# A change to a kernel

A Trainium2 kernel in raw Bass. Each change is traced through the code before it is run; then its result is given, and at the end why.

## The inputs

From the reference program:

~~~python
D_MODEL = 1024
BATCH = 1
SEQ = 128
DEPTH = 1
DEC_BATCH = 1
DEC_SEQ = 256
PAST_LEN = 128
GRID_W = 64
EPS = 1e-6
GLA_HEADS = 4
GLA_DK = 64
GLA_DV = 128
GLA_GATE_RANK = 16
GLA_GATE_NORM = 16.0
GLA_CHUNK = 32
GLA_KEY_W = GLA_HEADS * GLA_DK
GLA_VAL_W = GLA_HEADS * GLA_DV
MLA_HEADS = 4
Q_LORA = 256
KV_LORA = 128
NOPE_DIM = 64
ROPE_DIM = 32
V_DIM = 128
QK_DIM = NOPE_DIM + ROPE_DIM
MLA_OUT_W = MLA_HEADS * V_DIM
ROPE_THETA = 10000.0
ATTN_BLOCK = 128
MIX_W = GLA_VAL_W + MLA_OUT_W
IN_WIDTHS = (GLA_KEY_W, GLA_KEY_W, GLA_VAL_W, GLA_VAL_W, GLA_GATE_RANK, GLA_GATE_RANK, Q_LORA, KV_LORA, ROPE_DIM)
D_IN = sum(IN_WIDTHS)
N_EXPERTS = 64
TOP_K = 8
N_GROUPS = 8
TOPK_GROUPS = 4
D_EXPERT = 256
ROUTED_SCALE = 2.5
MOE_BLOCK = 128
kernel_name = 'hybrid_gla_mla_moe_diffusion_step'
~~~

The reference program's inputs, by name, type and shape:

~~~text
x_prompt: float32 [1, 128, 1024]
x_sample: float32 [1, 256, 1024]
c: float32 [1, 1024]
state_gla_fwd: float32 [1, 1, 4, 64, 128]
state_gla_bwd: float32 [1, 1, 4, 64, 128]
cache_mla_ckv: float32 [1, 1, 128, 128]
cache_mla_krope: float32 [1, 1, 128, 32]
c_ctx: float32 [1024]
w_ada: float32 [1, 1024, 6144]
b_ada: float32 [1, 6144]
g_norm1: float32 [1, 1024]
g_norm2: float32 [1, 1024]
w_in: float32 [1, 1024, 1984]
w_gk_fwd: float32 [1, 16, 256]
b_gk_fwd: float32 [1, 256]
w_gk_bwd: float32 [1, 16, 256]
b_gk_bwd: float32 [1, 256]
g_gla_out: float32 [1, 128]
g_q_lora: float32 [1, 256]
w_uq: float32 [1, 256, 384]
g_kv_lora: float32 [1, 128]
w_ukv: float32 [1, 128, 768]
g_qk_q: float32 [1, 96]
g_qk_k: float32 [1, 96]
w_out: float32 [1, 1024, 1024]
w_router: float32 [1, 1024, 64]
b_router: float32 [1, 64]
w_exp_gate: float32 [1, 64, 1024, 256]
w_exp_up: float32 [1, 64, 1024, 256]
w_exp_down: float32 [1, 64, 256, 1024]
w_sh_gate: float32 [1, 1024, 256]
w_sh_up: float32 [1, 1024, 256]
w_sh_down: float32 [1, 256, 1024]
~~~

## The kernel

This version passes the check below. Parts that the changes do not touch are left out, as marked.

~~~python
from contextlib import ExitStack
import numpy as np
import concourse.bass as bass
from concourse import mybir
F32 = mybir.dt.float32
F32R = mybir.dt.float32r
BF16 = mybir.dt.bfloat16
I32 = mybir.dt.int32
ALU = mybir.AluOpType
ACT = mybir.ActivationFunctionType
AX = mybir.AxisListType
P = 128
D = 1024
NC = D // P
NT = 3
TOK = NT * P
EPS = 1e-6
GH, GDK, GDV = 4, 64, 128
MH, NOPE, ROPE, VD = 4, 64, 32, 128
QK = NOPE + ROPE
QL, KL = 256, 128
NE, NG, TOPG, TOPK, DE = 64, 8, 4, 8, 256
SCALE_OUT = 2.5
# ... lines 24 to 27 left out
QTR = 32
QPU = P // QTR
PAIR = 2 * P
# ... lines 31 to 34 left out
UNITS = NUNIT + 2
# ... lines 36 to 38 left out
def shape_constants():
    i = np.arange(P)
    ident = np.eye(P, dtype=np.float32)
    before = (i[:, None] <= i[None, :]).astype(np.float32)
    after = (i[:, None] >= i[None, :]).astype(np.float32)
# ... lines 44 to 46 left out
    pos = np.arange(2 * P)
# ... lines 48 to 53 left out
    earlier = np.broadcast_to((np.arange(NG)[None, :] < np.arange(NG)[:, None]).reshape(1, NG * NG), (P, NG * NG))
# ... lines 55 to 92 left out
def build(nc, A, O):
    ctx = ExitStack()
    with ctx:
        base = (nc.sbuf_base + 63) // 64 * 64
        def at(name, off, shape, dt=F32):
            return nc.alloc_sbuf_tensor_at(name, shape, dt, offset=base + int(off * KB))
# ... lines 99 to 110 left out
        mixedT = at("mixedT", 22, [P, NC, TOK])
# ... lines 112 to 114 left out
        key = at("key", 58.875, [P, 4, MH, QK])
# ... lines 116 to 127 left out
        w_out = at("w_out", 124, [P, NC, D])
# ... lines 129 to 151 left out
        slotrow = keep[:, 3 * P:3 * P + PAIR]
# ... lines 153 to 157 left out
        def tc(n):
            return tconst[:, TCW[n][0]:TCW[n][0] + TCW[n][1]]
        def row(n):
            return rows[:, RW[n][0]:RW[n][0] + RW[n][1]]
# ... lines 162 to 189 left out
        sso, vo, ro, to = sm(NT, MH), sm(NT, MH), sm(NT, MH), sm(NT, MH)
# ... lines 191 to 196 left out
        names = ("consts_in x_in cols_in w_mla_in w_qk_in w_v_in w_g_in w_u_in cache_in state_in brow_in bank0_zero bank4_zero modrow_zero selc_ready "
                 "w_out_in silu_ready mod1_sb modT_done xn_ready h_ready xT_done xT_sb proj_done proj_sb "
                 "ada1_used misc_done misc_sb rn_in rn_ln rn_out cqn_ready ckv_ready gate_e gate_l gate_d "
# ... lines 200 to 202 left out
        S = {n: sem(n) for n in names}
        ada1_in = [sem(f"ada1_in{k}") for k in range(4)]
        ada2_in = [sem(f"ada2_in{k}") for k in range(2)]
        gt1 = at("gt1", 94, [P, 2, D])
        mul2 = at("mul2", 102, [P, 2, D])
        add2 = at("add2", 110, [P, 2, D])
# ... lines 209 to 215 stand in the diff
        h2h = at("h2h", 10, [P, NT, NC, P], F32R)
        h2l = at("h2l", 22, [P, NT, NC, P], F32R)
        w_shgu = at("w_shgu", 156, [P, 2, NC, DE])
        w_shd = at("w_shd", 174, [P, 2, D])
        sh_sil = at("sh_sil", 61, [P, DE])
        sh_a = [at(f"sh_a{t}", 58 + t, [P, DE]) for t in range(NT)]
        sh_aT = at("sh_aT", 74, [P, 2, P])
        acc = at("acc", 34, [P, NT, D])
        rt = at("rt", 190, [P, RT_W])
        rtb = at("rtb", 202, [P, 3 * NE + 2 * P + NE + 2], BF16)
        posq = at("posq", 5.5, [P, NT, UNITS * QPU])
# ... lines 227 to 230 left out
        raw_dn = [[at(f"raw_dn{k}{j}", 142 + 16 * k + 8 * j, [P, 2, D]) for j in range(2)] for k in range(2)]
        xs = at("xs", 46, [P, NC, PAIR])
        ys = at("ys", 54, [P, 2, D], F32R)
        pick = at("pick", 190, [P, NT, PAIR], F32R)
# ... lines 235 to 245 left out
        x1b = at("x1b", 10, [P, NT, D])
        gt2 = at("gt2", 22, [P, 2, D])
        x1_dram = nc.dram_tensor("x1_spill", [P, NT, D], F32, kind="Internal").ap()
        gt2_dram = nc.dram_tensor("gt2_spill", [2, D], F32, kind="Internal").ap()
# ... lines 250 to 260 left out
        score, select, weight, picked = (rtile(NT, NE) for _ in range(4))
        top2 = rtile(NT * NG, 8)
        gscore, grank, gmask = rtile(NT, NG), rtile(NT, NG), rtile(NT, NG)
        gcmp, gcmp2 = rtile(NT, NG, NG), rtile(NT, NG, NG)
        top8 = rtile(NT, 8)
        wsum = rtile(NT)
# ... lines 267 to 274 left out
        gslot, gtok, gtmp = sm(2), sm(2), sm(2, 2 * QPU)
        maskb = rtb[:, 0:3 * NE].rearrange("p (t e) -> p t e", e=NE)
        strictb, onesb = rtb[:, 3 * NE:3 * NE + P], rtb[:, 3 * NE + P:3 * NE + 2 * P]
# ... lines 278 to 284 stand in the diff
        S.update({n: sem(n) for n in names2})
        gu_in = [sem(f"gu_in{k}") for k in range(2)]
# ... lines 287 to 289 left out
        misc = (["ckvT"] + [f"z{k}" for k in range(4)] + ["cqT0", "cqT1"]
                + [f"kv{t}{n}" for t in range(4) for n in range(2)] + [f"qm{t}" for t in range(NT)]
                + [f"keyT{h}" for h in range(MH)] + [f"qryT{h}" for h in range(MH)]
# ... lines 293 to 300 stand in the diff
                + [f"b{v}{s}{n}" for v in range(3) for s in range(2) for n in range(2)] + ["q0", "q1"]
                + ["h00", "h01", "r0", "h10", "h11", "r1", "h20", "h21", "r2"])
        proj_no = {n: k for k, n in enumerate(proj)}
        NADA = 16
        def mbank(n, w=512):
            return ps[:, 5 + misc_no[n] % 3, 0:w]
        def pbank(n, w=512):
            return ps[:, proj_no[n] % 4, 0:w]
        combos = [(0, 0), (1, 0), (0, 1), (1, 2)]
        @block.sync
        def _(sp):
# ... lines 312 to 317 left out
            w_ada = rows_pc(A["w_ada"][0], 6 * D)
            for c in range(4):
                sp.dma_start(ada1[:, c, :], w_ada[:, c, 0:2 * D]).then_inc(ada1_in[c], 16)
# ... lines 321 to 324 left out
            for c in range(4, NC):
                sp.wait_ge(S["ada1_used"], c - 3)
                sp.dma_start(ada1[:, c - 4, :], w_ada[:, c, 0:2 * D]).then_inc(ada1_in[c - 4], 16)
# ... lines 328 to 336 left out
            bias = A["b_ada"][0:1, 2 * D:].rearrange("a (v n m) -> a v n m", n=2, m=512)
# ... lines 338 to 340 left out
            for k in range(NADA):
# ... lines 342 to 344 left out
                sp.dma_start(ada2[k % 2][:], w_ada[:, 2 * g:2 * g + 2, (2 + v) * D:(3 + v) * D]).then_inc(ada2_in[k % 2], 16)
                if k == 1:
                    sp.wait_ge(S["misc_done"], misc_no["z0"])
# ... lines 348 to 355 left out
            sp.wait_ge(S["misc_sb"], misc_no["U1"] + 1)
            for d, name in ((0, "new_fwd"), (1, "new_bwd")):
                sp.dma_start(O[name][0, 0].rearrange("(b h) k v -> (h k) b v", h=2), state1[:, d]).then_inc(S["out_done"], 16)
            sp.wait_ge(S["misc_done"], misc_no["o2"] + 1)
# ... lines 360 to 365 left out
            sp.dma_start(gt2_dram, gtrow[:]).then_inc(S["gt2_out"], 16)
# ... lines 367 to 379 left out
            def experts_of(unit):
                return [sp.value_load(jobs[0:1, bass.ds(unit * 2 + j, 1)] if not isinstance(unit, int)
                                      else jobs[0:1, unit * 2 + j:unit * 2 + j + 1], min_val=0, max_val=NE - 1) for j in range(2)]
            sp.wait_ge(S["gt2_out"], 16)
# ... lines 384 to 388 left out
            for t in range(NT):
                sp.wait_ge(S["x1_ready"], t + 1)
# ... lines 391 to 399 stand in the diff
            load_dn(1, second)
            sp.wait_ge(S["tables_ready"], 1)
# ... lines 402 to 411 left out
            sp.wait_ge(S["x1_out"], 16 * NT)
# ... lines 413 to 422 left out
        def _(pe):
            def mm(out, l, r, first, last):
                return nc.tensor.matmul(out, l, r, start=first, stop=last)
            def open_misc(n):
                k = misc_no[n]
                if k >= 3:
                    pe.wait_ge(S["misc_sb"], k - 2)
                return mbank(n)
            def open_proj(n):
# ... lines 432 to 434 left out
                return pbank(n)
# ... lines 436 to 514 left out
            pe.wait_ge(S["misc_sb"], misc_no["ckvT"] + 1)
# ... lines 516 to 520 left out
            pe.wait_ge(S["misc_sb"], misc_no["cqT1"] + 1)
# ... lines 522 to 546 left out
            pe.wait_ge(S["misc_sb"], misc_no["qryT3"] + 1)
# ... lines 548 to 565 left out
            def gla_out(t):
                pe.wait_ge(S["misc_sb"], misc_no[f"A{t}1"] + 1)
# ... lines 568 to 585 left out
            def prob_v(t):
                pe.wait_ge(S["misc_sb"], misc_no[f"p{t}T3"] + 1)
# ... lines 588 to 603 left out
            pe.wait_ge(S["misc_sb"], misc_no["kendT1"] + 1)
# ... lines 605 to 624 left out
            pe.wait_ge(S["misc_sb"], misc_no["p0T"] + 1)
            o = open_misc("pv0")
# ... lines 627 to 641 left out
            for v in range(3):
                for s in range(2):
                    for n in range(2):
                        o = open_proj(f"b{v}{s}{n}")
                        mm(o, selc[0:98, n, s:s + 1].to_broadcast([98, P]), modrow[0:98, v], True, True)\
# ... lines 647 to 650 left out
            def mixed_t(t):
                pe.wait_ge(S["mix_done"], t + 1)
                for n in range(2):
                    o = open_misc(f"mT{t}{n}")
# ... lines 655 to 666 stand in the diff
                for n in range(2):
                    o = open_proj(f"h{t}{n}")
                    for c in range(4):
                        last = nc.tensor.transpose(o[:, c * P:(c + 1) * P], h2[:, t, 4 * n + c::NC], ident)
# ... lines 671 to 678 left out
            def shared_up(t):
                pe.wait_ge(S["shgu_in"], 32)
                o = open_misc(f"sg{t}")
                for c in range(NC):
                    last = mm(o, h2T[:, c, t * P:(t + 1) * P], w_shgu[:, :, c, :], c == 0, c == NC - 1)
                last.then_inc(S["misc_done"], 1)
            def shared_down(t):
                pe.wait_ge(S["shd_in"], 16)
                pe.wait_ge(S["sh_a_ready"], t + 1)
                o = open_misc(f"sa{t}")
                for f in range(2):
                    last = nc.tensor.transpose(o[:, f * P:(f + 1) * P], sh_a[t][:, f::2], ident)
                last.then_inc(S["misc_done"], 1)
                pe.wait_ge(S["misc_sb"], misc_no[f"sa{t}"] + 1)
                for n in range(2):
                    o = open_misc(f"sd{t}{n}")
                    for f in range(2):
# ... lines 696 to 716 stand in the diff
            for t in range(NT):
                for b in range(t + 1):
                    last = mm(o[:, t * NE:(t + 1) * NE], strictb if b == t else onesb, maskb[:, b, :], b == 0, b == t)
            last.then_inc(S["misc_done"], 1)
            o = open_misc("key")
            for t in range(NT):
                mm(o[0:NE, 0:NE], slotsb, maskb[:, t, :], t == 0, False)
            mm(o[0:NE, 0:NE], ones[0:1, 0:NE], lc("minus")[0:1], False, True)
            for t in range(NT):
                mm(o[0:NE, NE:NE + 2], maskb[:, t, :], countb, t == 0, False)
            mm(o[0:NE, NE:NE + 2], lc("minus")[0:1], ident[0:1, 0:2], False, True).then_inc(S["misc_done"], 1)
            pe.wait_ge(S["misc_sb"], misc_no["pos"] + 1)
            for n, z in (("tabP", posp), ("tabG", weight)):
                o = open_misc(n)
                for t in range(NT):
                    last = nc.tensor.transpose(o[0:NE, t * P:(t + 1) * P], z[:, t, :], ident)
                last.then_inc(S["misc_done"], 1)
            pe.wait_ge(S["ownm_ready"], 1)
# ... lines 735 to 740 stand in the diff
                for t in range(NT):
                    last = mm(o[:, t * QMAIN:(t + 1) * QMAIN], z[0:NE, t, :], ownm[0:NE], True, True)
                last.then_inc(S["misc_done"], 1)
# ... lines 744 to 749 stand in the diff
            mm(o[0:1, NOVER:NOVER + 1], ntile[0:NE], ones[0:NE, 0:1], True, True).then_inc(S["misc_done"], 1)
            halves = owner[0:NE].unsqueeze(2).to_broadcast([NE, NOVER, 2])
            o = open_misc("overJ")
            for t in range(NT):
                w = o[:, t * QOVER:(t + 1) * QOVER].rearrange("p (j h) -> p j h", h=2)
                mm(w, poT[0:NE, t, :], halves, True, False)
                last = mm(w, ones[0:NE], offs[0:NE].unsqueeze(2).to_broadcast([NE, NOVER, 2]), False, True)
            last.then_inc(S["misc_done"], 1)
            o = open_misc("overK")
# ... lines 759 to 762 left out
            def gather(p, q):
                for cc in range(2):
                    for t in range(NT):
                        for h in (h2h, h2l):
                            last = mm(ps[:, 4 + q, cc * PAIR:(cc + 1) * PAIR], h[:, t, 2 * q + cc, :], pick[:, t, :],
                                      t == 0 and h is h2h, t == NT - 1 and h is h2l)
                last.then_inc(S["gather_done"], 1)
            def gate_slots(first):
                for k in range(2):
                    for t in range(NT):
                        g = gmov[:, t, first + k, :] if isinstance(first, int) else gmov[:, t, bass.ds(first + k, 1), :].rearrange("p a b -> p (a b)")
                        last = mm(ps[:, 3, PAIR + k * GCOL:PAIR + (k + 1) * GCOL], pick[:, t, k * P:(k + 1) * P], g, t == 0, t == NT - 1)
# ... lines 775 to 808 left out
            def scatter(p, half, ks):
# ... lines 810 to 812 left out
                for k in ks:
                    if half or k > 3:
                        pe.wait_ge(S["acc_done"], 6 * i + k - 3)
                    t, n = k // 2, k % 2
                    for z in range(2):
# ... lines 818 to 828 stand in the diff
            pe.wait_ge(S["pick_ready"], 1)
            for q in range(4):
# ... lines 831 to 834 left out
            def pair(p, wide):
# ... lines 836 to 844 left out
                pe.wait_ge(S["pick_ready"], p + 2)
# ... lines 846 to 857 left out
        def _(act):
            chain = [0]
            def own(i):
                chain[0] += 1
                i.then_inc(S["act_chain"], 1)
                act.wait_ge(S["act_chain"], chain[0])
            roots = [0]
            def root(v, t, r):
# ... lines 866 to 868 left out
                nc.scalar.activation(r, t, ACT.Exp, scale=-0.5).then_inc(S["rn_out"], 1)
            def take(n, out, w=512, rowsn=P, scale=None):
                act.wait_ge(S["proj_done"], proj_no[n] + 1)
                i = pbank(n, w)[0:rowsn]
                if scale is None:
# ... lines 874 to 879 stand in the diff
            for t in range(NT):
                i = nc.scalar.activation(sq[:, 0:D], x_sb[:, t, :], ACT.Square, accum_out=ss1[:, t:t + 1])
                own(i)
            act.sem_inc(S["rn_ln"], 1)
# ... lines 884 to 887 left out
            take("lr", lrT[:], TOK, 32)
            for t in range(NT):
                take(f"mla{t}", mla[:, t, :], QL + KL + ROPE)
# ... lines 891 to 894 left out
            act.sem_inc(S["rn_ln"], 1)
            root(v2, t2, r2)
            for k in range(4):
                take(f"qk{k}", qkT[:, k, :], TOK, P, GDK ** -0.5 if k < 2 else None)
            act.wait_ge(S["misc_sb"], misc_no["z3"] + 1)
            own(nc.scalar.activation(decay_p[:], decay_m[:], ACT.Abs))
            own(nc.scalar.activation(decay_p[:], decay_p[:], ACT.Exp, scale=-1.0))
            nc.scalar.activation(decay_p[:], decay_p[:], ACT.Ln, bias=1.0).then_inc(S["gate_l"], 1)
            take("v0", v_sb[:, 0, :])
            act.wait_ge(S["gate_d"], 1)
            nc.scalar.activation(gex, gsm, ACT.Exp, scale=1.0 / GATE_NORM).then_inc(S["decay_ready"], 1)
            nc.scalar.activation(decay_p[:], decay_m[:], ACT.Exp, scale=1.0 / GATE_NORM).then_inc(S["decay_ready"], 1)
            act.wait_ge(S["decay_ready"], 2)
            nc.scalar.activation(decay_m[:], decay_m[:], ACT.Exp, scale=-1.0 / GATE_NORM).then_inc(S["decay_ready"], 1)
            take("v1", v_sb[:, 1, :])
            root(vk, tk, rk)
            take("v2", v_sb[:, 2, :])
            root(vq, tq, rq)
            for t in range(NT):
                take(f"g{t}", g_sb[:, t, :])
            act.wait_ge(S["max_ready"], 1)
            for h in range(MH):
                i = nc.scalar.activation(prob0[:, h, :], pbank("s0")[:, h * P:(h + 1) * P], ACT.Exp,
# ... lines 918 to 920 left out
            act.sem_inc(S["proj_sb"], 1)
            for t in (1, 2):
                if t == 2:
                    act.wait_ge(S["misc_done"], misc_no["p1T3"] + 1)
                for h in range(MH):
                    act.wait_ge(S["max_ready"], 1 + (t - 1) * MH + h + 1)
                    nc.scalar.activation(prob[:, h, :], pbank(f"s{t}{h}", TOK), ACT.Exp,
# ... lines 928 to 930 left out
                    act.sem_inc(S["proj_sb"], 1)
                if t == 1:
                    act.wait_ge(S["misc_done"], misc_no["qm2"] + 1)
                    nc.scalar.activation(gexp[:], g_sb[:], ACT.Exp, scale=-1.0).then_inc(S["silu_g"], 1)
            root(vo, to, ro)
            for v in range(3):
                for s in range(2):
                    for n in range(2):
                        act.wait_ge(S["proj_done"], proj_no[f"b{v}{s}{n}"] + 1)
                        dst = (gt1, add2, mul2)[v][:, s, n * 512:(n + 1) * 512]
                        nc.scalar.activation(dst, pbank(f"b{v}{s}{n}"), ACT.Identity, bias=1.0 if v == 2 else 0.0)\
                            .then_inc(S["proj_sb"], 1)
            for n in range(2):
                take(f"q{n}", gtrow[:, n * 512:(n + 1) * 512], 512, 2)
            def norm2(t):
                act.wait_ge(S["x1_ready"], t + 1)
                nc.scalar.activation(sq3[:], x1[:, t], ACT.Square, accum_out=ss3[:, t:t + 1]).then_inc(S["sq_done"], 1)
                act.wait_ge(S["sq_done"], t + 1)
                root(v3[:, t:t + 1], t3[:, t:t + 1], r3[:, t:t + 1])
            def h2_take(t):
                for n in range(2):
                    act.wait_ge(S["proj_done"], proj_no[f"h{t}{n}"] + 1)
                    nc.scalar.copy(h2T[:, 4 * n:4 * n + 4, t * P:(t + 1) * P],
# ... lines 954 to 980 stand in the diff
                act.wait_ge(S["gated"], u + 1)
                nc.scalar.activation(sil[:], ps[:, 0, 0:DE], ACT.Silu).then_inc(S["silu_done"], 1)
# ... lines 983 to 993 left out
            def tokens(p, q):
                act.wait_ge(S["gather_done"], 4 * p + q + 1)
                nc.scalar.copy(xs[:, 2 * q:2 * q + 2, :].rearrange("p c s -> p (c s)"), ps[:, 4 + q, :]).then_inc(S["xs_act"], 1)
            act.wait_ge(S["shared_done"], 1)
            act.sem_inc(S["ast_ready"], 1)
            tokens(0, 0)
            tokens(0, 2)
            act.wait_ge(S["zeroed"], 2)
            n_pairs = act.value_load(jobs[0:1, NJOB:NJOB + 1], min_val=NMAIN // 2, max_val=NUNIT // 2)
            with act.Fori(0, n_pairs) as p:
# ... lines 1004 to 1013 left out
        def _(dve):
            V = nc.vector
            chain = [0]
            def own(i):
                chain[0] += 1
                i.then_inc(S["dve_chain"], 1)
                dve.wait_ge(S["dve_chain"], chain[0])
# ... lines 1021 to 1028 left out
            def take(n):
                dve.wait_ge(S["misc_done"], misc_no[n] + 1)
                return mbank(n)
            def freed(i):
                i.then_inc(S["misc_sb"], 1)
# ... lines 1034 to 1051 left out
            V.tensor_scalar(v1, ss1, 1.0 / D, EPS, ALU.mult, ALU.add).then_inc(S["rn_in"], 1)
# ... lines 1053 to 1109 left out
            V.tensor_copy(gsm[:, 2, :].unsqueeze(2), seg_p[:, :, P - 1:P]).then_inc(S["gate_e"], 1)
# ... lines 1111 to 1159 left out
            dve.sem_inc(S["key_ready"], 1)
            ada()
            qk_norm(qry, NT, ssq, vq, tq, rq, gqs[:], False)
            dve.sem_inc(S["qry_ready"], 1)
# ... lines 1164 to 1185 left out
            def gla_masks(t):
                if t:
                    dve.wait_ge(S["misc_done"], misc_no[f"o{t - 1}"] + 1)
# ... lines 1189 to 1196 left out
            def prob_take(t):
                if t == 2:
                    dve.wait_ge(S["misc_done"], misc_no["pv1"] + 1)
# ... lines 1200 to 1219 left out
            dve.wait_ge(S["misc_sb"], misc_no["U1"] + 1)
# ... lines 1221 to 1224 left out
            for d in range(2):
                near, far = (1, 2) if d == 0 else (2, 1)
                for b in range(2):
                    own(V.scalar_tensor_tensor(state1[:, 2 + d, b, :], state0[:, d, b, :], g(2, d, b, near), state1[:, 2 + d, b, :],
                                               ALU.mult, ALU.add))
                    for hh in range(2):
                        r = slice(hh * GDK, (hh + 1) * GDK)
# ... lines 1232 to 1234 left out
            i = take("p0T")
            freed(V.tensor_copy(prob0T[:].rearrange("p h q -> p (h q)"), i))
# ... lines 1237 to 1248 left out
            V.reciprocal(gexp[:], gexp[:]).then_inc(S["g1_ready"], 1)
# ... lines 1250 to 1254 left out
            dve.wait_ge(S["misc_sb"], misc_no["o2"] + 1)
            og = mixed[:, :, 0:512].rearrange("p t (h w) -> p t h w", h=GH)
            for t in range(NT):
                own(V.tensor_tensor(osq[:, 0:512], mixed[:, t, 0:512], mixed[:, t, 0:512], ALU.mult))
                own(V.tensor_reduce(sso[:, t, :], osq[:, 0:512].rearrange("p (h w) -> p h w", h=GH), AX.X, ALU.add))
# ... lines 1260 to 1262 left out
            for t in range(NT):
                own(V.tensor_tensor(og[:, t], og[:, t], ro[:, t, :].unsqueeze(2).to_broadcast([P, GH, GDV]), ALU.mult))
                V.tensor_tensor(mixed[:, t, 0:512], mixed[:, t, 0:512], g_sb[:, t, :], ALU.mult).then_inc(S["mix_done"], 1)
            ada(NADA)
            def mixed_take(t):
# ... lines 1268 to 1282 stand in the diff
                dve.wait_ge(S["sq_done"], t + 1)
                V.tensor_scalar(v3[:, t:t + 1], ss3[:, t:t + 1], 1.0 / D, EPS, ALU.mult, ALU.add).then_inc(S["rn_in"], 1)
                root(v3[:, t:t + 1], t3[:, t:t + 1], r)
                own(V.scalar_tensor_tensor(h2[:, t], x1[:, t], r, mul2[:, s], ALU.mult, ALU.mult))
                V.tensor_tensor(h2[:, t], h2[:, t], add2[:, s], ALU.add).then_inc(S["h2_ready"], 1)
# ... lines 1288 to 1290 left out
            residual(0)
            mixed_take(1)
            dve.wait_ge(S["mod_rows"], 1)
# ... lines 1294 to 1349 stand in the diff
            own(V.tensor_copy(ncol[0:NE], i[0:NE, NE:NE + 2]))
            freed(V.tensor_scalar(kcmp[0:NE], i[0:NE, 0:NE], ncol[0:NE, 0:1], None, ALU.is_gt))
            dve.wait_ge(S["misc_sb"], misc_no["key"] + 1)
            own(V.tensor_reduce(rank[0:NE], kcmp[0:NE], AX.X, ALU.add))
            V.tensor_scalar(ownm[0:NE], lc("rankof")[0:NE], rank[0:NE], None, ALU.is_equal).then_inc(S["ownm_ready"], 1)
            i = take("tabP")
            freed(V.tensor_copy(poT[0:NE].rearrange("p t j -> p (t j)"), i[0:NE, 0:TOK]))
            i = take("tabG")
            freed(V.tensor_copy(gaT[0:NE].rearrange("p t j -> p (t j)"), i[0:NE, 0:TOK]))
            i = take("tabR")
            freed(V.tensor_copy(jobs[0:1, 0:NE], i[0:1, 0:NE]))
            dve.wait_ge(S["misc_sb"], misc_no["tabR"] + 1)
            dve.sem_inc(S["jobs_ready"], 1)
            V.tensor_scalar(wide[0:NE], rank[0:NE], float(WIDE), float(QTR), ALU.is_lt, ALU.mult)
            own(V.tensor_scalar(narrow[0:NE], rank[0:NE], float(NE - WIDE), float(QTR), ALU.is_ge, ALU.mult))
            own(V.scalar_tensor_tensor(cap[0:NE], wide[0:NE], float(SLOT), narrow[0:NE], ALU.add, ALU.subtract))
            own(V.tensor_tensor(excess[0:NE], ncol[0:NE, 1:2], cap[0:NE], ALU.subtract))
# ... lines 1367 to 1372 stand in the diff
                                         off[:, :, 0:QMAIN].to_broadcast([P, NT, QMAIN]), ALU.add, ALU.subtract))
            def gates(i, a, b):
                i = i[:, 0:NT * (b - a) * QPU].rearrange("p (t u j) -> p t u j", t=NT, j=QPU)
# ... lines 1376 to 1381 stand in the diff
            ov = lc("over")[0:NE]
            own(V.tensor_tensor(end[0:NE], base[0:NE], ntile[0:NE], ALU.add))
            own(V.tensor_scalar(owner[0:NE], ov, base[0:NE], None, ALU.is_ge))
            own(V.tensor_scalar(owner2[0:NE], ov, end[0:NE], None, ALU.is_lt))
# ... lines 1386 to 1391 stand in the diff
            dve.wait_ge(S["misc_sb"], misc_no["overR"] + 1)
            own(V.tensor_reduce(pcount[0:1], pcmp[0:1], AX.X, ALU.add))
            own(V.tensor_scalar(jobs[0:1, NJOB:NJOB + 1], pcount[0:1], float(NMAIN // 2), None, ALU.add))
            i = take("overJ")
            V.memset(posq[:, :, QMAIN + QOVER:], -1.0)
            freed(V.scalar_tensor_tensor(posq[:, :, QMAIN:QMAIN + QOVER], i[:, 0:NT * QOVER].rearrange("p (t j) -> p t j", t=NT), -1.0,
                                         off[:, :, QMAIN:].to_broadcast([P, NT, QOVER]), ALU.add, ALU.subtract))
            V.memset(gmov[:, :, NUNIT:, :].bitcast(F32), 0.0)
            V.memset(gmov[:, :, 0:NUNIT, 2 * QPU + 1:].bitcast(F32), 0.0)
            V.tensor_copy(gmov[:, :, 0:NUNIT, 2 * QPU:2 * QPU + 1], number.unsqueeze(2).unsqueeze(3).to_broadcast([P, NT, NUNIT, 1]))
# ... lines 1402 to 1426 stand in the diff
                V.tensor_copy(gtok.unsqueeze(2), o[:, :, 2 * QPU:2 * QPU + 1])
                V.tensor_tensor(gtmp, o[:, :, 0:2 * QPU], mine.unsqueeze(1).to_broadcast([P, 2, 2 * QPU]), ALU.mult).then_inc(S["gtmp_ready"], 1)
                dve.wait_ge(S["gtmp_ready"], p + 1)
                V.tensor_reduce(gslot, gtmp, AX.X, ALU.add).then_inc(S["slots_done"], 1)
                dve.wait_ge(S["slots_done"], p + 1)
            def places(k):
                V.tensor_scalar(place[:, k, :], token, gtok[:, k:k + 1], None, ALU.is_equal).then_inc(S["place_ready"], 1)
# ... lines 1434 to 1442 left out
            def low_y(p, half):
                u = 2 * p + half
                for n in range(2):
                    dve.wait_ge(S["yh_done"], 2 * u + n + 1)
                    h = slice(n * 512, (n + 1) * 512)
                    V.tensor_tensor(ys[:, 1, h], ps[:, 1 + n, :], ys[:].bitcast(F32)[:, 0, h], ALU.subtract).then_inc(S["yl_done"], 1)
            def add_scattered(p, half):
                i = 2 * p + half
                for k in range(6):
                    dve.wait_ge(S["scat_done"], 6 * i + k + 1)
                    a = acc[:, k // 2, k % 2 * 512:(k % 2 + 1) * 512]
# ... lines 1454 to 1460 stand in the diff
            dve.sem_inc(S["place_ready"], 1)
            places(0)
            n_pairs = dve.value_load(jobs[0:1, NJOB:NJOB + 1], min_val=NMAIN // 2, max_val=NUNIT // 2)
            with dve.Fori(0, n_pairs) as p:
                dve.wait_ge(S["gates_done"], p + 1)
                picks(p + 1)
# ... lines 1467 to 1481 left out
            for t in range(NT):
                own(V.tensor_tensor(acc[:, t], acc[:, t], gt2[:, min(t, 1)], ALU.mult))
                V.tensor_tensor(x1b[:, t], x1b[:, t], acc[:, t], ALU.add).then_inc(S["y_ready"], 1)
        @block.gpsimd
        def _(pool):
            G = nc.gpsimd
            pool.wait_ge(S["ada1_used"], NC)
            G.memset(modrow[:], 0.0).then_inc(S["modrow_zero"], 1)
            pool.wait_ge(S["cache_in"], 32)
            pool.wait_ge(S["proj_sb"], proj_no["mla2"] + 1)
            for t in range(NT):
                i = G.tensor_copy(krope[:, t, :], mla[:, t, QL + KL:])
                i.then_inc(S["pool_chain"], 1)
            pool.wait_ge(S["pool_chain"], NT)
            for t in range(4):
                i = G.tensor_copy(key[:, t, :, NOPE:], krope[:, t, :].unsqueeze(1).to_broadcast([P, MH, ROPE]))
                i.then_inc(S["pool_chain"], 1)
            pool.wait_ge(S["pool_chain"], NT + 4)
            pool.sem_inc(S["krope_ready"], 1)
            pool.wait_ge(S["qe_ready"], 1)
            G.memset(stateP[:], 0.0).then_inc(S["zero_ready"], 1)
            pool.wait_ge(S["g1_ready"], 1)
            pool.wait_ge(S["proj_sb"], proj_no["g2"] + 1)
            G.tensor_tensor(g_sb[:], g_sb[:], gexp[:], ALU.mult).then_inc(S["pool_chain"], 1)
            pool.wait_ge(S["pool_chain"], NT + 5)
            gw = g_sb[:].rearrange("p t (h w) -> p (t h) w", h=GH)
            G.tensor_tensor(gw, gw, row("g_gla_out").unsqueeze(1).to_broadcast([P, NT * GH, GDV]), ALU.mult)\
                .then_inc(S["mix_ready"], 1)
# ... lines 1510 to 1521 stand in the diff
          "g_norm2", "w_in", "w_uq", "w_ukv", "w_out", "w_router", "w_exp_gate", "w_exp_up", "w_exp_down", "w_sh_gate",
          "w_sh_up", "w_sh_down")
def kernel(**inputs):
# ... lines 1525 to 1531 left out
    arrays["c_cols"] = _np.ascontiguousarray(_np.concatenate(
        [pc(a["c_ctx"]), pc(a["c"][0]), pc(a["g_norm1"][0]), pc(a["b_ada"][0, 0:D]), pc(a["b_ada"][0, D:2 * D]),
         a["b_gk_fwd"][0].reshape(2, P).T, a["b_gk_bwd"][0].reshape(2, P).T], 1))
    arrays["c_rows"] = _np.concatenate([a[n][0] for n in ("g_gla_out", "g_q_lora", "g_kv_lora", "g_qk_q", "g_qk_k",
                                                          "b_router")])[None]
# ... lines 1537 to 1552 left out
~~~

## The check

Each version is built for the chip and then run in the instruction-level simulator with its race detector on. The run must end, and the outputs must be finite and agree with the reference within bounds. A version can fail by a data race, a semaphore race, a deadlock, NaN or inf, wrong values, a read of memory that it has not written, or a refusal by the build. The simulator fills memory that was never written with NaN and refuses most reads of bytes that still belong to an earlier tile.

## Change 1, to the kernel above

~~~diff
--- before.py
+++ after.py
@@ -209,7 +209,7 @@
         xtmp = at("xtmp", 118, [P, D])
         w_router = at("w_router", 122, [P, NC, NE])
         x1 = at("x1", 46, [P, NT, D])
-        sq3 = at("sq3", 10, [P, D])
+        sq3 = at("sq3", 183, [P, D])
         g2row = at("g2row", 58, [P, D])
         h2 = at("h2", 34, [P, NT, D])
         h2T = at("h2T", 62, [P, NC, TOK])
@@ -278,7 +278,7 @@
         slotsb, countb = rtb[:, 3 * NE + 2 * P:4 * NE + 2 * P], rtb[:, 4 * NE + 2 * P:]
         ss3, v3, r3, t3 = sm(NT), sm(NT), sm(NT), sm(NT)
         names2 = ("x1_in w_router_in shgu_in shd_in g2_in late_in mod_rows gt2_out x1_out x1_ready sq_done h2_ready "
-                 "h2s_ready score_ready mask_ready cnt_sb ownm_ready owner_ready jobs_ready tables_ready sh_sil_ready sh_a_ready "
+                 "score_ready mask_ready cnt_sb ownm_ready owner_ready jobs_ready tables_ready sh_sil_ready sh_a_ready "
                  "h2h_ready h2l_ready shared_done zeroed tail_in y_ready y_out "
                  "pick_ready gtmp_ready gather_done xs_act xs_dve gates_done slots_done place_ready up_done silu_done gated "
                  "turned ast_ready y_done yh_done yl_done scat_done acc_done").split()
@@ -293,8 +293,8 @@
                 + ["A00", "A01", "kendT0", "kendT1", "U0", "U1", "p0T", "o0"] + [f"p1T{h}" for h in range(MH)]
                 + ["A10", "A11", "pv0", "pv1", "o1"] + [f"p2T{h}" for h in range(MH)] + ["A20", "A21", "pv2", "o2"]
                 + ["mT00", "mT01", "wo00", "wo01", "mT10", "mT11", "wo10", "wo11", "mT20", "mT21", "wo20", "wo21"]
-                + ["sg0", "sg1", "sg2", "pos", "key", "tabP", "tabG", "tabR", "tabJ", "tabK", "start", "overR", "overJ", "overK"]
-                + [f"{n}" for t in range(NT) for n in (f"sa{t}", f"sd{t}0", f"sd{t}1")])
+                + ["sg0", "sg1", "pos", "key", "tabP", "tabG", "tabR", "sg2", "tabJ", "tabK", "start", "sa0", "sd00", "sd01",
+                   "overR", "overJ", "overK", "sa1", "sd10", "sd11", "sa2", "sd20", "sd21"])
         misc_no = {n: k for k, n in enumerate(misc)}
         proj = (["lr"] + [f"mla{t}" for t in range(NT)] + [f"qk{k}" for k in range(4)] + [f"v{t}" for t in range(NT)]
                 + [f"g{t}" for t in range(NT)] + ["s0"] + [f"s{t}{h}" for t in (1, 2) for h in range(MH)]
@@ -391,9 +391,9 @@
                 sp.dma_start(x1_dram[:, t], x1[:, t]).then_inc(S["x1_out"], 16)
             sp.wait_ge(S["jobs_ready"], 1)
             sp.wait_ge(S["out_done"], 64)
-            sp.wait_ge(S["misc_done"], misc_no["sg2"] + 1)
             first = experts_of(0)
             load_gu(0, first)
+            sp.wait_ge(S["misc_done"], misc_no["sg2"] + 1)
             load_dn(0, first)
             second = experts_of(1)
             load_gu(1, second)
@@ -655,12 +655,14 @@
                     for c in range(4):
                         last = nc.tensor.transpose(o[:, c * P:(c + 1) * P], mixed[:, t, 4 * n + c::NC], ident)
                     last.then_inc(S["misc_done"], 1)
-            def out_proj(t):
-                pe.wait_ge(S["misc_sb"], misc_no[f"mT{t}1"] + 1)
-                for n in range(2):
-                    o = open_misc(f"wo{t}{n}")
-                    for c in range(NC):
-                        last = mm(o, mixedT[:, c, t * P:(t + 1) * P], w_out[:, c, n * 512:(n + 1) * 512], c == 0, c == NC - 1)
+            def out_half(t, n, cs=range(NC)):
+                if cs[0] == 0:
+                    pe.wait_ge(S["misc_sb"], misc_no[f"mT{t}1"] + 1)
+                    open_misc(f"wo{t}{n}")
+                o = mbank(f"wo{t}{n}")
+                for c in cs:
+                    last = mm(o, mixedT[:, c, t * P:(t + 1) * P], w_out[:, c, n * 512:(n + 1) * 512], c == 0, c == NC - 1)
+                if cs[-1] == NC - 1:
                     last.then_inc(S["misc_done"], 1)
             def h2_t(t):
                 pe.wait_ge(S["h2_ready"], t + 1)
@@ -696,21 +698,22 @@
                         last = mm(o, sh_aT[:, f, :], w_shd[:, f, n * 512:(n + 1) * 512], f == 0, f == 1)
                     last.then_inc(S["misc_done"], 1)
             pe.wait_ge(S["w_out_in"], 16)
-            mixed_t(0)
-            out_proj(0)
-            mixed_t(1)
-            out_proj(1)
+            for t in range(2):
+                mixed_t(t)
+                for n in range(2):
+                    out_half(t, n)
             mixed_t(2)
             h2_t(0)
+            out_half(2, 0)
             router(0)
-            out_proj(2)
             h2_t(1)
+            out_half(2, 1, range(NC // 2))
             router(1)
+            out_half(2, 1, range(NC // 2, NC))
             shared_up(0)
             h2_t(2)
             router(2)
             shared_up(1)
-            shared_up(2)
             pe.wait_ge(S["mask_ready"], 1)
             pe.wait_ge(S["late_in"], 16)
             o = open_misc("pos")
@@ -735,6 +738,7 @@
             o = open_misc("tabR")
             mm(o[0:1, 0:NE].rearrange("p (u j) -> p u j", j=2), lc("percol")[0:NE],
                ownm[0:NE].rearrange("e (u q) -> e u q", q=QPU)[:, :, 0::QPU - 1], True, True).then_inc(S["misc_done"], 1)
+            shared_up(2)
             pe.wait_ge(S["misc_sb"], misc_no["tabG"] + 1)
             for n, z in (("tabJ", poT), ("tabK", gaT)):
                 o = open_misc(n)
@@ -744,6 +748,7 @@
             pe.wait_ge(S["cnt_sb"], 1)
             o = open_misc("start")
             mm(o[0:NE, 0:1], strict[0:NE, 0:NE], ntile[0:NE], True, True).then_inc(S["misc_done"], 1)
+            shared_down(0)
             pe.wait_ge(S["owner_ready"], 1)
             o = open_misc("overR")
             mm(o[0:1, 0:NOVER], lc("percol")[0:NE], owner[0:NE], True, True)
@@ -818,11 +823,11 @@
                         last = mm(ps[:, 4 + (6 * half + k) % 4, :], place[:, 1 - half, t * P:(t + 1) * P],
                                   ys[:, z, n * 512:(n + 1) * 512], z == 0, z == 1)
                     last.then_inc(S["scat_done"], 1)
+            for t in (1, 2):
+                shared_down(t)
             pe.wait_ge(S["tables_ready"], 1)
             pe.wait_ge(S["proj_sb"], len(proj))
-            for t in range(NT):
-                shared_down(t)
-            pe.wait_ge(S["h2s_ready"], 1)
+            pe.wait_ge(S["h2l_ready"], NT)
             pe.wait_ge(S["misc_sb"], len(misc))
             pe.sem_inc(S["turned"], 1)
             pe.sem_inc(S["y_done"], 2)
@@ -874,6 +879,7 @@
                     nc.scalar.copy(out, i).then_inc(S["proj_sb"], 1)
                 else:
                     nc.scalar.mul(out, i, scale).then_inc(S["proj_sb"], 1)
+            nc.scalar.preload_act_table_set("natural_log_exp_and_others")
             act.wait_ge(S["cols_in"], 16)
             nc.scalar.activation(cexp, ccol, ACT.Exp, scale=-1.0).then_inc(S["silu_g"], 1)
             act.wait_ge(S["x_in"], 32)
@@ -954,27 +960,31 @@
                                    pbank(f"h{t}{n}").rearrange("p (c j) -> p c j", c=4)).then_inc(S["proj_sb"], 1)
             def scores_take(t):
                 act.wait_ge(S["proj_done"], proj_no[f"r{t}"] + 1)
-                nc.scalar.activation(score[:, t, :], pbank(f"r{t}", NE), ACT.Sigmoid).then_inc(S["score_ready"], 1)
+                nc.scalar.activation(score[:, t, :], pbank(f"r{t}", NE), ACT.Exp, scale=-1.0).then_inc(S["score_ready"], 1)
                 act.wait_ge(S["score_ready"], t + 1)
                 act.sem_inc(S["proj_sb"], 1)
-            norm2(0)
-            norm2(1)
-            h2_take(0)
-            act.wait_ge(S["misc_done"], misc_no["wo21"] + 1)
-            norm2(2)
-            scores_take(0)
-            h2_take(1)
-            scores_take(1)
-            h2_take(2)
-            scores_take(2)
-            act.wait_ge(S["misc_done"], misc_no["wo21"] + 1)
-            for t in range(NT):
+            def high_x(t):
                 nc.scalar.copy(h2h[:, t], h2[:, t].rearrange("p (j c) -> p c j", c=NC)).then_inc(S["h2h_ready"], 1)
-            for t in range(NT):
+            def shared_silu(t):
                 if t:
                     act.wait_ge(S["sh_a_ready"], t)
                 act.wait_ge(S["misc_done"], misc_no[f"sg{t}"] + 1)
                 nc.scalar.activation(sh_sil[:], mbank(f"sg{t}")[:, 0:DE], ACT.Silu).then_inc(S["sh_sil_ready"], 1)
+            norm2(0)
+            norm2(1)
+            h2_take(0)
+            scores_take(0)
+            h2_take(1)
+            scores_take(1)
+            high_x(0)
+            high_x(1)
+            norm2(2)
+            h2_take(2)
+            scores_take(2)
+            shared_silu(0)
+            shared_silu(1)
+            high_x(2)
+            shared_silu(2)
             def silu(p, half):
                 u = 2 * p + half
                 act.wait_ge(S["up_done"], u + 1)
@@ -1268,15 +1278,16 @@
                 for n in range(2):
                     i = take(f"mT{t}{n}").rearrange("p (c j) -> p c j", c=4)
                     freed(V.tensor_copy(mixedT[:, 4 * n:4 * n + 4, t * P:(t + 1) * P], i))
-            def residual(t):
+            def residual(t, ns=range(2)):
                 s = min(t, 1)
-                for n in range(2):
+                for n in ns:
                     h = slice(n * 512, (n + 1) * 512)
                     i = take(f"wo{t}{n}")
                     freed(V.tensor_tensor(xtmp[:, h], i, gt1[:, s, h], ALU.mult))
                     dve.wait_ge(S["misc_sb"], misc_no[f"wo{t}{n}"] + 1)
                     last = V.tensor_tensor(x1[:, t, h], x1[:, t, h], xtmp[:, h], ALU.add)
-                last.then_inc(S["x1_ready"], 1)
+                    if n:
+                        last.then_inc(S["x1_ready"], 1)
             def norm2(t):
                 s = min(t, 1)
                 r = r3[:, t:t + 1]
@@ -1294,56 +1305,74 @@
             norm2(0)
             residual(1)
             mixed_take(2)
+            def low_x(t):
+                dve.wait_ge(S["h2h_ready"], t + 1)
+                V.tensor_tensor(h2l[:, t], h2[:, t].rearrange("p (j c) -> p c j", c=NC), h2h[:].bitcast(F32)[:, t], ALU.subtract)\
+                    .then_inc(S["h2l_ready"], 1)
+            def route(a, b):
+                n = b - a
+                dve.wait_ge(S["score_ready"], b)
+                own(V.tensor_scalar(score[:, a:b], score[:, a:b], 1.0, None, ALU.add))
+                own(V.reciprocal(score[:, a:b], score[:, a:b]))
+                own(V.tensor_tensor(select[:, a:b], score[:, a:b], row("b_router").unsqueeze(1).to_broadcast([P, n, NE]), ALU.add))
+                for k in range(a * NG, b * NG):
+                    last = V.max(top2[:, k, :], select[:, k // NG, k % NG * 8:k % NG * 8 + 8])
+                own(last)
+                g = slice(a * NG, b * NG)
+                gs = gscore.rearrange("p t g -> p (t g)")[:, g]
+                own(V.tensor_tensor(gs.unsqueeze(2), top2[:, g, 0:1], top2[:, g, 1:2], ALU.add))
+                other = gscore[:, a:b].unsqueeze(2).to_broadcast([P, n, NG, NG])
+                self_ = gscore[:, a:b].unsqueeze(3).to_broadcast([P, n, NG, NG])
+                V.tensor_tensor(gcmp[:, a:b], other, self_, ALU.is_gt)
+                own(V.tensor_tensor(gcmp2[:, a:b], other, self_, ALU.is_equal))
+                tie = gcmp2[:, a:b].rearrange("p t g h -> p t (g h)")
+                own(V.tensor_tensor(tie, tie, tc("earlier").unsqueeze(1).to_broadcast([P, n, NG * NG]), ALU.mult))
+                own(V.tensor_tensor(gcmp[:, a:b], gcmp[:, a:b], gcmp2[:, a:b], ALU.add))
+                gr = grank.rearrange("p t g -> p (t g)")[:, g]
+                own(V.tensor_reduce(gr, gcmp[:, a:b].rearrange("p t g h -> p (t g) h"), AX.X, ALU.add))
+                gm = gmask.rearrange("p t g -> p (t g)")[:, g]
+                own(V.tensor_scalar(gm, gr, float(TOPG), 1.0, ALU.is_lt, ALU.subtract))
+                s3 = select[:, a:b].rearrange("p t (g e) -> p (t g) e", e=8)
+                own(V.scalar_tensor_tensor(s3, gm.unsqueeze(2).to_broadcast([P, n * NG, 8]), 1e30, s3, ALU.mult, ALU.add))
+                for t in range(a, b):
+                    last = V.max(top8[:, t, :], select[:, t, :])
+                own(last)
+                for t in range(a, b):
+                    last = V.match_replace(picked[:, t, :], top8[:, t, :], select[:, t, :], 2e30)
+                own(last)
+                own(V.tensor_scalar(picked[:, a:b], picked[:, a:b], 1e30, None, ALU.is_ge))
+                last = V.tensor_copy(maskb[:, a:b], picked[:, a:b])
+                if b == NT:
+                    last.then_inc(S["mask_ready"], 1)
+                else:
+                    own(last)
+                own(V.tensor_tensor(weight[:, a:b], score[:, a:b], picked[:, a:b], ALU.mult))
+                own(V.tensor_reduce(wsum[:, a:b], weight[:, a:b], AX.X, ALU.add))
+                own(V.reciprocal(wsum[:, a:b], wsum[:, a:b]))
+                own(V.scalar_tensor_tensor(weight[:, a:b], weight[:, a:b], SCALE_OUT,
+                                           wsum[:, a:b].unsqueeze(2).to_broadcast([P, n, NE]), ALU.mult, ALU.mult))
             norm2(1)
-            residual(2)
-            norm2(2)
-            dve.wait_ge(S["gt2_out"], 16)
+            residual(2, (0,))
             V.tensor_copy(strictb, strict)
             V.tensor_copy(onesb, ones)
             V.tensor_scalar(slotsb, ones[:, 0:NE], float(NE), None, ALU.mult)
             V.memset(countb[:, 0:1], float(NE))
             V.memset(countb[:, 1:2], 1.0)
+            route(0, 2)
+            residual(2, (1,))
+            norm2(2)
+            low_x(0)
+            low_x(1)
             dve.wait_ge(S["late_in"], 16)
-            dve.wait_ge(S["score_ready"], NT)
-            own(V.tensor_tensor(select, score, row("b_router").unsqueeze(1).to_broadcast([P, NT, NE]), ALU.add))
-            for k in range(NT * NG):
-                last = V.max(top2[:, k, :], select[:, k // NG, k % NG * 8:k % NG * 8 + 8])
-            own(last)
-            gs = gscore.rearrange("p t g -> p (t g)")
-            own(V.tensor_tensor(gs.unsqueeze(2), top2[:, :, 0:1], top2[:, :, 1:2], ALU.add))
-            other = gscore.unsqueeze(2).to_broadcast([P, NT, NG, NG])
-            self_ = gscore.unsqueeze(3).to_broadcast([P, NT, NG, NG])
-            V.tensor_tensor(gcmp, other, self_, ALU.is_gt)
-            own(V.tensor_tensor(gcmp2, other, self_, ALU.is_equal))
-            own(V.tensor_tensor(gcmp2.rearrange("p t g h -> p t (g h)"), gcmp2.rearrange("p t g h -> p t (g h)"),
-                                tc("earlier").unsqueeze(1).to_broadcast([P, NT, NG * NG]), ALU.mult))
-            own(V.tensor_tensor(gcmp, gcmp, gcmp2, ALU.add))
-            gr = grank.rearrange("p t g -> p (t g)")
-            own(V.tensor_reduce(gr, gcmp.rearrange("p t g h -> p (t g) h"), AX.X, ALU.add))
-            gm = gmask.rearrange("p t g -> p (t g)")
-            own(V.tensor_scalar(gm, gr, float(TOPG), 1.0, ALU.is_lt, ALU.subtract))
-            s3 = select.rearrange("p t (g e) -> p (t g) e", e=8)
-            own(V.scalar_tensor_tensor(s3, gm.unsqueeze(2).to_broadcast([P, NT * NG, 8]), 1e30, s3, ALU.mult, ALU.add))
-            for t in range(NT):
-                last = V.max(top8[:, t, :], select[:, t, :])
-            own(last)
-            for t in range(NT):
-                last = V.match_replace(picked[:, t, :], top8[:, t, :], select[:, t, :], 2e30)
-            own(last)
-            own(V.tensor_scalar(picked, picked, 1e30, None, ALU.is_ge))
-            V.tensor_copy(maskb, picked).then_inc(S["mask_ready"], 1)
-            own(V.tensor_tensor(weight, score, picked, ALU.mult))
-            own(V.tensor_reduce(wsum, weight, AX.X, ALU.add))
-            own(V.reciprocal(wsum, wsum))
-            own(V.scalar_tensor_tensor(weight, weight, SCALE_OUT, wsum.unsqueeze(2).to_broadcast([P, NT, NE]), ALU.mult, ALU.mult))
+            route(2, NT)
             def shared_act(t):
                 dve.wait_ge(S["sh_sil_ready"], t + 1)
                 i = take(f"sg{t}")
                 freed(V.tensor_tensor(sh_a[t][:], i[:, DE:], sh_sil[:], ALU.mult))
                 dve.wait_ge(S["misc_sb"], misc_no[f"sg{t}"] + 1)
                 dve.sem_inc(S["sh_a_ready"], 1)
-            for t in range(NT):
-                shared_act(t)
+            shared_act(0)
+            shared_act(1)
             i = take("pos")
             freed(V.scalar_tensor_tensor(posp, i[:, 0:NT * NE].rearrange("p (t e) -> p t e", t=NT), 1.0, picked, ALU.add, ALU.mult))
             i = take("key")
@@ -1367,6 +1396,7 @@
             own(V.tensor_scalar(cmpc[0:NE], lc("step")[0:NE], excess[0:NE], None, ALU.is_lt))
             V.tensor_reduce(ntile[0:NE], cmpc[0:NE], AX.X, ALU.add).then_inc(S["cnt_sb"], 1)
             dve.wait_ge(S["cnt_sb"], 1)
+            shared_act(2)
             i = take("tabJ")
             off = lc("qoff").unsqueeze(1)
             freed(V.scalar_tensor_tensor(posq[:, :, 0:QMAIN], i[:, 0:NT * QMAIN].rearrange("p (t j) -> p t j", t=NT), -1.0,
@@ -1376,6 +1406,14 @@
                 own(V.tensor_copy(gmov[:, :, a:b, 0:QPU], i))
                 freed(V.tensor_tensor(gmov[:, :, a:b, QPU:2 * QPU], i, gmov[:].bitcast(F32)[:, :, a:b, 0:QPU], ALU.subtract))
             gates(take("tabK"), 0, NMAIN)
+            def picks(p):
+                cols_ = posq[:, :, bass.ds(p * 2 * QPU, 2 * QPU)] if not isinstance(p, int) else posq[:, :, 0:2 * QPU]
+                V.tensor_tensor(pick[:].rearrange("p t (j s) -> p t j s", s=QTR),
+                                slotrow.rearrange("p (j s) -> p j s", s=QTR).unsqueeze(1).to_broadcast([P, NT, 2 * QPU, QTR]),
+                                cols_.unsqueeze(3).to_broadcast([P, NT, 2 * QPU, QTR]), ALU.is_equal).then_inc(S["pick_ready"], 1)
+            dve.wait_ge(S["misc_sb"], misc_no["tabK"] + 1)
+            picks(0)
+            low_x(2)
             i = take("start")
             freed(V.tensor_copy(base[0:NE], i[0:NE, 0:1]))
             dve.wait_ge(S["misc_sb"], misc_no["start"] + 1)
@@ -1386,6 +1424,15 @@
             own(V.tensor_tensor(owner[0:NE], owner[0:NE], owner2[0:NE], ALU.mult))
             own(V.tensor_scalar(offs[0:NE], ov, base[0:NE], -float(SLOT), ALU.subtract, ALU.mult))
             V.scalar_tensor_tensor(offs[0:NE], offs[0:NE], cap[0:NE], owner[0:NE], ALU.subtract, ALU.mult).then_inc(S["owner_ready"], 1)
+            def shared_out(t):
+                i = take(f"sa{t}")
+                if t:
+                    dve.wait_ge(S["misc_done"], misc_no[f"sd{t - 1}1"] + 1)
+                freed(V.tensor_copy(sh_aT[:].rearrange("p f j -> p (f j)"), i[:, 0:2 * P]))
+                for n in range(2):
+                    i = take(f"sd{t}{n}")
+                    freed(V.tensor_copy(acc[:, t, n * 512:(n + 1) * 512], i))
+            shared_out(0)
             i = take("overR")
             own(V.tensor_copy(jobs[0:1, NE:NJOB], i[0:1, 0:NOVER]))
             freed(V.tensor_scalar(pcmp[0:1], lc("four")[0:1], i[0:1, NOVER:NOVER + 1], None, ALU.is_lt))
@@ -1402,25 +1449,13 @@
             gates(take("overK"), NMAIN, NUNIT)
             dve.wait_ge(S["misc_sb"], misc_no["overK"] + 1)
             dve.sem_inc(S["tables_ready"], 1)
-            dve.wait_ge(S["h2s_ready"], 1)
-            for t in range(NT):
-                i = take(f"sa{t}")
-                if t:
-                    dve.wait_ge(S["misc_done"], misc_no[f"sd{t - 1}1"] + 1)
-                freed(V.tensor_copy(sh_aT[:].rearrange("p f j -> p (f j)"), i[:, 0:2 * P]))
-                for n in range(2):
-                    i = take(f"sd{t}{n}")
-                    freed(V.tensor_copy(acc[:, t, n * 512:(n + 1) * 512], i))
+            shared_out(1)
+            shared_out(2)
             dve.wait_ge(S["misc_sb"], len(misc))
             dve.sem_inc(S["shared_done"], 1)
             dve.wait_ge(S["x1_out"], 16 * NT)
             V.memset(place[:].bitcast(F32), 0.0).then_inc(S["zeroed"], 1)
             V.memset(ys[:].bitcast(F32), 0.0).then_inc(S["zeroed"], 1)
-            def picks(p):
-                cols_ = posq[:, :, bass.ds(p * 2 * QPU, 2 * QPU)] if not isinstance(p, int) else posq[:, :, 0:2 * QPU]
-                V.tensor_tensor(pick[:].rearrange("p t (j s) -> p t j s", s=QTR),
-                                slotrow.rearrange("p (j s) -> p j s", s=QTR).unsqueeze(1).to_broadcast([P, NT, 2 * QPU, QTR]),
-                                cols_.unsqueeze(3).to_broadcast([P, NT, 2 * QPU, QTR]), ALU.is_equal).then_inc(S["pick_ready"], 1)
             def gate_slots(p):
                 dve.wait_ge(S["gates_done"], p + 1)
                 o = ps[:, 3, PAIR:PAIR + 2 * GCOL].rearrange("p (k g) -> p k g", k=2)
@@ -1454,7 +1489,6 @@
                     V.tensor_tensor(a, a, ps[:, 4 + (6 * half + k) % 4, :], ALU.add).then_inc(S["acc_done"], 1)
             dve.sem_inc(S["gated"], 1)
             dve.sem_inc(S["yl_done"], 2)
-            picks(0)
             tokens(0, 1)
             tokens(0, 3)
             gate_slots(0)
@@ -1510,12 +1544,6 @@
             pool.wait_ge(S["proj_sb"], proj_no["b211"] + 1)
             pool.wait_ge(S["g2_in"], 16)
             G.tensor_tensor(mul2[:], mul2[:], g2row[:].unsqueeze(1).to_broadcast([P, 2, D]), ALU.mult).then_inc(S["mod_rows"], 1)
-            for t in range(NT):
-                pool.wait_ge(S["h2h_ready"], t + 1)
-                G.tensor_tensor(h2l[:, t], h2[:, t].rearrange("p (j c) -> p c j", c=NC), h2h[:].bitcast(F32)[:, t], ALU.subtract)\
-                    .then_inc(S["h2l_ready"], 1)
-            pool.wait_ge(S["h2l_ready"], NT)
-            pool.sem_inc(S["h2s_ready"], 1)
 _OUTS = [("y_prompt", (1, P, D)), ("y_sample", (1, 2 * P, D)), ("new_fwd", (1, 1, GH, GDK, GDV)),
          ("new_bwd", (1, 1, GH, GDK, GDV)), ("new_ckv", (1, 1, P, KL)), ("new_krope", (1, 1, P, ROPE))]
 _WHOLE = ("x_prompt", "x_sample", "state_gla_fwd", "state_gla_bwd", "cache_mla_ckv", "cache_mla_krope", "w_ada", "b_ada",
~~~

### Trace

1. Hunks in order.
- `sq3` moves from offset 10 to 183 (183 to 187 KB).
- `h2s_ready` is dropped.
- `misc` is reordered: `sg2` after `tabR`, `sa0/sd00/sd01` after `start`; `mbank` is `5 + misc_no % 3`.
- SP: the `sg2` wait moves below `load_gu(0, first)`.
- PE: `out_half` splits `wo21` around `router(1)`; `shared_up(2)` and `shared_down(t)` move; the wait on `h2s_ready` becomes `h2l_ready >= NT`.
- ACT: table preload; `Sigmoid` becomes `Exp(-x)`; `high_x` and `shared_silu` are reordered; both waits on `wo21` go.
- DVE: `residual` by halves, `low_x` comes from Pool, `route(a, b)`, the `gt2_out` wait goes, `picks(0)` and `shared_out` move earlier.
- Pool: the `h2l` block and its waits go.

2. `misc` order. With mT00 = k: wo00 k+2, wo01 k+3, mT10 k+4, wo11 k+7, mT20 k+8, mT21 k+9, wo20 k+10, wo21 k+11, sg0 k+12. PE issues wo20, wo21, sg0, sg1, pos, key, tabP, tabG, tabR, sg2, tabJ, tabK, start, sa0, sd00, sd01, overR, overJ, overK, sa1 to sd21. DVE frees them in that same sequence. Both match the list.

3. Split group. `out_half(2, 1, range(4))` opens with `c == 0`; the second half has c = 4..7, `stop` at 7, one increment. Between them `router(1)` is read by ACT through `pbank`, banks 0 to 3, while wo21 lies in 5 to 7. The group keeps its written-bits.

4. `h2l` (22 to 34) lies over `mixedT` (22 to 34). `low_x(0)` follows `residual(2, (1,))`, whose `take("wo21")` waits for the last matmul that reads `mixedT`. That wait orders the overwrite.

5. `h2h` (10 to 22) and `sq3`. `sq3` left offset 10, so `norm2(2)` after `high_x(0)` does not clobber `h2h[:, 0]`. At 183 it sits above `w_shd` (174 to 182) and below `rt` (190). `high_x(0)` follows `scores_take(1)`, so it is behind `h2_ready >= 2` through `h2_t(1)` and `proj_done`. The offset of `mixed` is left out; `mixed_t(2)`, its last printed PE reader, precedes `router(1)` on PE in any case.

6. `acc` (34 to 46) lies over `h2` (34 to 46). `shared_out(0)` writes `acc[:, 0]` = `h2[:, 0]`. Readers: `h2_t(0)` on PE, before sd00; `high_x(0)`, waited by `low_x(0)`; `low_x(0)` itself on DVE, whose completion is followed by many `own` waits in `route(2, NT)`. For t = 2, `low_x(2)` waits `h2h_ready >= 3` and precedes `shared_out(2)`, with `own` waits between. Each overwrite comes after its readers.

7. `sh_aT` (74 to 75) starts where `h2T` (62 to 74) ends. `sh_sil` (61) is reused under `sh_a_ready >= t`. `shared_silu(1)` needs `shared_act(0)`, which DVE reaches after `route(2, NT)`, which needs `scores_take(2)`, issued earlier on ACT. No cycle there. `shared_silu(2)` needs sg2, opened at `misc_sb >= no(tabP)+1`, freed by DVE before `shared_act(2)`.

8. Cycle check around `route(0, 2)`. It waits `score_ready >= 2`. PE `router(1)` needs `h2_t(1)` (`h2_ready >= 2`, from `norm2(1)`, earlier on DVE) and the opening of wo21 at `misc_sb >= k+9`, given by `mixed_take(2)`. ACT `norm2(2)` now comes after `scores_take(1)` and waits `x1_ready >= 3` from `residual(2, (1,))`. All are met in turn.

9. `score_ready >= 2`: ACT waits `score_ready >= t + 1` after each increment, so the count names one instruction. `1/(1 + exp(-x))` is the sigmoid. The name `natural_log_exp_and_others` is a set listed in the Trainium skill, "ScalarE: Activation LUTs"; on `preload_act_table_set` the Trainium skill does not say.

10. The removed `dve.wait_ge(S["gt2_out"], 16)`. It stood directly before `V.tensor_copy(strictb, strict)`, the first write to `rtb` (202) and ahead of all `rt` writes by DVE. The increment comes from `sp.dma_start(gt2_dram, gtrow[:])`. Does `gtrow` share bytes with `rt` or `rtb`? Its allocation is left out. After the change no printed DVE line waits on `gt2_out`. An indirect order would need an SP DMA issued after `sp.wait_ge(S["gt2_out"], 16)` (line 383) that DVE depends on; lines 384 to 388 are left out. ACT writes `score` in `rt` with no such wait in the old code either, behind `router(t)`, whose waits are left out. This stays open on the printed lines.

11. `late_in`. In the old code `dve.wait_ge(S["late_in"], 16)` preceded the whole routing block. Now `route(0, 2)` runs before it and only `route(2, NT)` after it. What does `route` read that a DMA writes? `row("b_router")` from `rows`, whose siblings `g_gla_out` and `g_qk_q` are used long before, and `tc("earlier")` from `tconst`. Late tables go through a different accessor, `lc(...)`, first read by DVE at `lc("rankof")`, which is after the wait. The DMAs behind `tconst` and `late_in` are left out, so no race is shown from this move.

12. `pick` (190 KB, 3 x 256 x 4 = 3072 bytes, so 190 to 193) lies over the start of `rt`. The first `rtile` line printed gives `score, select, weight, picked`, 768 bytes each, 3072 together; lines 250 to 260 may place others first. `picks(0)` used to run after `shared_done`. Now it runs after `misc_sb >= no(tabK)+1`. Readers of those four: `weight` by the PE transposes of tabG, done before DVE took tabG; `picked` by the `pos` step on DVE; `score` and `select` inside `route`. All finish before tabK is freed. If `posp`, `poT` or `gaT` sat there instead, `overJ` reads `poT` later; their places are left out.

13. `picks(0)` reads `posq[:, :, 0:8]`, written by the `freed` tabJ instruction; `misc_sb >= no(tabK)+1` covers it. `pick_ready` still rises once before the loop.

14. `load_gu(0, first)` now issues behind `jobs_ready` only, before sg2 completes. `shared_up(2)` reads `h2T` (62 to 74) and `w_shgu` (156 to 172). `raw_dn[0]` spans 142 to 158, overlaps `w_shgu`, and keeps the sg2 wait. The gate/up buffers are left out. `raw_dn[1]` spans 158 to 174, clear of `w_shd` and `sq3`.

15. PE tail. `shared_down(1)` and `(2)` now precede the `tables_ready` wait. sa1 opens at `misc_sb >= no(overR)+1`, in overR's bank; the `sh_aT` rewrite waits `misc_done` of `sd{t-1}1`. The gather reads `h2h` and `h2l` behind `h2l_ready >= 3`, and each `low_x` waits for its `high_x`.

16. `residual(2, (0,))` adds into `x1[:, 2, 0:512]` with no increment; the second half increments `x1_ready` later on the same engine, after the `own` waits of `route(0, 2)`. The count remains 3.

17. Weighing. No printed line forces a fault. The open points are the dropped `gt2_out` wait and the early `load_gu(0)`, each of which would show as a data race, and both turn on allocations that are left out. The riskiest printed access is `picks(0)` over `rt`, closed by `dve.wait_ge(S["misc_sb"], misc_no["tabK"] + 1)`. The forecast is a pass, with a data race as the likeliest alternative.

Verdict before the run: it passes the check (chance of passing: 57 in 100).

### Result

The version failed with a data race.

~~~text
RaceCondition: Single-core race (core 0)
WRITE(xs_137) without proper synchronization with prior op READ(x1_108) that updates x1_out to 16, but this WRITE only waited on x1_out >= 0. The prior op is SDMA packets on HWDGE queue of SP (qSPDynamicHW) engines 0,1,2,3,4,5,6,7,8,9,10,11,12,13,14,15 (#57 on engine 0).
Prior Instruction I-236 :  SP DMACopy wait:S[x1_ready]>=1 out=[dt.float32@x1_spill_set:[[3072, 128], [1, 1024]]] in=[dt.float32@x1_108_set:[[3072, 128], [1, 1024]]] queue=qSPDynamicHW mode=Copy oob_is_err=True cce_op=AluOpType.bypass single_packet=False ant_dge_precooked=True  update:S[x1_out]+=16
Current Instruction I-2337 : ACT TensorCopy wait:S[gather_done]>=1 out=[dt.float32@xs_137_set:[[2048, 128], [1, 512]]] in=[dt.float32@ps_set+2048:[[4096, 128], [1, 512]]]  update:S[xs_act]++1
~~~

## Trying a fix

ACT's `tokens(0, 0)` writes `xs` (46 to 54 KB) over `x1` (46 to 58 KB), while SP's first spill, `x1_dram[:, t]` from `x1[:, t]`, may still read it. ACT waits only on `shared_done` and `gather_done`. DVE raises `shared_done` before its own wait for `x1_out` at `16 * NT`. Formerly `picks(0)` stood after that wait, so `pick_ready` and then `gather_done` carried it through PE to ACT. Moving `picks(0)` behind `tabK` removed that order. A repair has to put all three spills before ACT's writes. Raising `shared_done` after the `x1_out` wait does so for `tokens(0, 0)` and `tokens(0, 2)` and leaves `picks(0)` early. DVE's own `tokens` and the `ys` memset already follow the wait.

~~~diff
--- before.py
+++ after.py
@@ -1453,6 +1453,6 @@
             shared_out(2)
             dve.wait_ge(S["misc_sb"], len(misc))
+            dve.wait_ge(S["x1_out"], 16 * NT)
             dve.sem_inc(S["shared_done"], 1)
-            dve.wait_ge(S["x1_out"], 16 * NT)
             V.memset(place[:].bitcast(F32), 0.0).then_inc(S["zeroed"], 1)
             V.memset(ys[:].bitcast(F32), 0.0).then_inc(S["zeroed"], 1)
~~~

ACT passes `shared_done` only after DVE has seen `x1_out` at 48, so all reads of `x1` by the spills precede both ACT writes of `xs`. The spills are issued before `jobs_ready` is awaited and need nothing from `shared_done`, so no cycle arises, and no count changes. The remaining risk is a later fault hidden by this one, likely in the expert loop or a left-out allocation; that is the smaller weight. Chance of passing: 84 in 100.

The patched version passed the check.

The run confirms that raising `shared_done` behind the `x1_out` wait cures the fault; the patched version was not run on a chip. `picks(0)` stays early. ACT's `ast_ready` is now held back as well; a wait just before `tokens(0, 0)` would leave it free. The cause's "has to put all three spills before ACT's writes" is too wide: both writes lie in 46 to 52 KB, which only the first two spills read. The full 48 is still the count that proves those two done.

## Why change 1 failed

The rule comes from the Trainium skill, "DMA: Bandwidth & Descriptors": a DMA's full completion count is the ordering that a kernel has for it. It holds for the source bytes too. Before the change, DVE's `x1_out` wait protected them, since it stood ahead of `picks(0)` and so of every gather. ACT's wait on `zeroed`, which also lies behind it, comes only after both copies.

A chip is exposed too: a late spill would store gathered tokens in `x1_spill`. The spill is issued much earlier, so it likely wins in most runs (not run).

The trace in hindsight. Steps 12 and 13 stopped short. Step 12 says "`picks(0)` used to run after `shared_done`" and checks only the bytes under `pick`. Step 13 closes with "`pick_ready` still rises once before the loop". Neither asked what ordering `pick_ready` carried besides its count, though the diff prints the jumped wait between `shared_done` and the old `picks(0)`. No step followed `pick_ready` through the gather to ACT, and none compared `xs = at("xs", 46, ...)` with `x1 = at("x1", 46, ...)`, both printed.

Step 17's "No printed line forces a fault" is therefore false, and so is its "The riskiest printed access is `picks(0)` over `rt`": the access at fault is ACT's write of `xs` over `x1`. Step 14's "behind `jobs_ready` only" is also false, since `sp.wait_ge(S["out_done"], 64)` still stands before `load_gu(0, first)`; the fault does not turn on it. Its two open points, the dropped `gt2_out` wait and the early `load_gu(0, first)`, both stand unchanged in the patched version, where the check reported neither.

To carry over. When an instruction that increments a semaphore moves earlier on its engine, list every wait that it jumps over. Follow its semaphore to the downstream reads and writes on other engines, and check whether any of them touches bytes that relied on a jumped wait and has no other order. Here it was a write over a buffer that an unfinished DMA may still read.
